# A change to a kernel

A Trainium2 kernel in Tile for eight cores. Each change is traced through the code before it is run; then its result is given, and at the end why.

## The inputs

From the reference program:

~~~python
D_MODEL = 2048
BATCH = 1
SEQ = 512
DEPTH = 1
EPS = 1e-6
HEAD_DIM = 128
GLA_HEADS = 4
GLA_DK = 64
GLA_DV = 128
GLA_GATE_RANK = 16
GLA_TAU = 16.0
GLA_CHUNK = 64
DIL_HEADS = 12
DIL_PATTERNS = ((128, 1), (512, 4), (2048, 16))
ROPE_THETA = 500000.0
ROPE_DIM = HEAD_DIM // 4
MASK_VALUE = -1e30
PEER_HEADS = 8
PEER_NKEYS = 128
PEER_NEXPERTS = PEER_NKEYS * PEER_NKEYS
PEER_QDIM = 256
PEER_TOPK = 16
PEER_TOKEN_BLOCK = 128
GLA_QK_W = GLA_HEADS * GLA_DK
GLA_V_W = GLA_HEADS * GLA_DV
DIL_W = DIL_HEADS * HEAD_DIM
MIX_W = GLA_V_W + DIL_W
IN_SPLITS = (GLA_QK_W, GLA_QK_W, GLA_V_W, GLA_GATE_RANK, GLA_GATE_RANK, GLA_V_W, DIL_W, DIL_W, DIL_W)
IN_W = sum(IN_SPLITS)
kernel_name = 'hybrid_gla_dilated_peer_encoder'
_drawn_inputs = setup_float32
def setup_float32(seed: int = 0) -> dict:
    key = jax.random.key(0)
    ks = jax.random.split(key, 16)
    f32 = jnp.float32
    def nrm(k, shape, scale):
        return jax.random.normal(k, shape, f32) * scale
    def gain(k, shape):
        return 1.0 + 0.02 * jax.random.normal(k, shape, f32)
    L = DEPTH
    return {
        'x': nrm(ks[0], (BATCH, SEQ, D_MODEL), 1.0),
        'norm1_g': gain(ks[1], (L, D_MODEL)),
        'w_in': nrm(ks[2], (L, D_MODEL, IN_W), D_MODEL ** -0.5),
        'gla_up_f': nrm(ks[3], (L, GLA_GATE_RANK, GLA_QK_W), GLA_GATE_RANK ** -0.5),
        'gla_bias_f': nrm(ks[4], (L, GLA_QK_W), 0.1),
        'gla_up_b': nrm(ks[5], (L, GLA_GATE_RANK, GLA_QK_W), GLA_GATE_RANK ** -0.5),
        'gla_bias_b': nrm(ks[6], (L, GLA_QK_W), 0.1),
        'gla_out_g': gain(ks[7], (L, GLA_V_W)),
        'q_norm_g': gain(ks[8], (L, HEAD_DIM)),
        'k_norm_g': gain(ks[9], (L, HEAD_DIM)),
        'w_out': nrm(ks[10], (L, MIX_W, D_MODEL), MIX_W ** -0.5),
        'norm2_g': gain(ks[11], (L, D_MODEL)),
        'peer_w_query': nrm(ks[12], (L, D_MODEL, PEER_HEADS * PEER_QDIM), D_MODEL ** -0.5),
        'peer_sub_keys': nrm(ks[13], (L, PEER_HEADS, 2, PEER_NKEYS, PEER_QDIM // 2), (PEER_QDIM // 2) ** -0.5),
        'peer_down': nrm(ks[14], (L, PEER_NEXPERTS, D_MODEL), D_MODEL ** -0.5),
        'peer_up': nrm(ks[15], (L, PEER_NEXPERTS, D_MODEL), PEER_HEADS ** -0.5),
    }
def setup_float32(seed=0):
    import zlib
    import numpy as np
    out = dict(_drawn_inputs(seed))
    spreads = {}
    factors = {'gla_bias_f': 3.024,
     'gla_bias_b': 2.943,
     'gla_out_g': 12.24,
     'q_norm_g': 6.661,
     'k_norm_g': 5.796,
     'norm2_g': 10.897}
    for name, (base, spread) in spreads.items():
        noise = np.random.default_rng([zlib.crc32(name.encode()), seed]).standard_normal(out[name].shape)
        drawn = base * np.exp(spread * noise) if base else spread * noise
        out[name] = jnp.asarray(drawn.astype(out[name].dtype))
    for name, factor in factors.items():
        out[name] = (out[name] * factor).astype(out[name].dtype)
    return out
def setup_inputs():
    return {k: jnp.asarray(v).astype(jnp.bfloat16) for k, v in setup_float32(0).items()}
~~~

## The kernel

This version passes the check below. Parts that the changes do not touch are left out, as marked.

~~~python
import numpy as np
from concourse import mybir
import concourse.bass as bass
BF, F16, F32 = mybir.dt.bfloat16, mybir.dt.float16, mybir.dt.float32
U16, I32 = mybir.dt.uint16, mybir.dt.int32
AL = mybir.AluOpType
AF = mybir.ActivationFunctionType
AX = mybir.AxisListType
EPS = 1e-6
DBG = []
def input_shard_spec():
    e = ("core_a", "core_b", "hbm")
    return {
        "norm2_g": (None, e),
        "w_out": (None, None, e),
        "peer_w_query": (None, None, e),
        "peer_sub_keys": (None, e, None, None, None),
    }
def _consts():
    a = np.arange(128)
    ident = np.eye(128)
    d = a[:, None] - (np.arange(896)[None, :] - 384)
    c = (abs(d) <= 64) * 1.0 + ((d % 4 == 0) & (abs(d) <= 256)) + (d % 16 == 0)
    T = np.where(c > 0, np.log(np.maximum(c, 1e-9)), -1e30)
# ... lines 25 to 31 left out
    ang = np.arange(512, dtype=np.float32)[:, None] * inv[None, :].astype(np.float32)
    cs = np.concatenate([np.cos(ang), np.sin(ang)], 1).reshape(4, 128, 32).transpose(1, 0, 2).reshape(128, 128)
    iota = np.broadcast_to(np.arange(128)[None], (128, 128))
    band = np.zeros((128, 240))
# ... lines 36 to 38 left out
    dg = np.tile(np.eye(16), (8, 1))
# ... lines 40 to 43 left out
    for S_ in range(8):
        for a_ in range(16):
            perm[a_:128:32, S_, 16 * S_ + a_] = 1
    return perm.reshape(128, 1024).astype(np.float16), c16, np.ascontiguousarray(cs).astype(np.float32), T.astype(np.float32), gla, masks
def kernel(tc, ins, outs):
    nc = tc.nc
    V, S, G, PE = nc.vector, nc.scalar, nc.gpsimd, nc.tensor
    x = ins["x"][0]
    w_in = ins["w_in"][0]
    out = outs[0][0]
    pid = nc.partition_id()
    groups = [list(range(8))]
    cp, c16, ccs, cT, cg, cm = _consts()
    def allx(dst, src, pat, kind):
        with tc.collective(replica_groups=groups, shared_outs=[dst], sems=1) as cc:
            (r,) = cc.sems
            inc = cc.remote_dma_broadcast_einops(dst, src, remote_sem=r, **{kind: pat})
            cc.wait_inc(r, inc, acquire=[dst])
    AG = "R p f -> S p R f"
    AA = "R p S f -> S p R f"
    P = tc.sbuf_pool(name="P", bufs=1)
    PS = tc.psum_pool(name="ps", bufs=8)
    with P as p, PS as ps:
        def bank(shape=(128, 512), dt=F32, name="bk"):
            return ps.tile(list(shape), dt, name=name, tag="b")
        cons = p.tile([128, 512], F16, name="cons")
        id16, iota16, band16, dg16 = cons[:, 0:128], cons[:, 128:256], cons[:, 256:496], cons[:, 496:512]
        ident = p.tile([128, 128], F32, name="ident")
        cs = p.tile([128, 128], F32, name="cs")
        idb = p.tile([128, 128], BF, name="idb")
        mhalf = p.tile([128, 32], F32, name="mhalf")
        V.memset(mhalf[:], -0.5)
        rows = p.tile([16, 128], BF, name="rows")
        rows2 = p.tile([8, 128], BF, name="rows2")
        gcols = p.tile([128, 32], F32, name="gcols")
        rs1 = p.tile([128, 4], F32, name="rs1")
        mixT = p.tile([128, 2, 512], F16, name="mixT")
        wo = p.tile([128, 16, 256], BF, name="wo", tag="wo")
        wq = p.tile([128, 16, 256], BF, name="wq", tag="wq")
        xc = p.tile([128, 4, 256], BF, name="xc", tag="xc")
        keys = p.tile([128, 2, 128], BF, name="keys")
        keysT = p.tile([128, 2, 128], F16, name="keysT")
        wt = [p.tile([128, 16, 512], BF, name=f"dT{i}", tag="wt", bufs=4) for i in range(2)]
        rt = [p.tile([128, 4, 2048], BF, name=f"rt{i}", tag="wt", bufs=4) for i in range(2)]
        V_MULT = AL.mult
        with tc.sbuf_pool(name="E", bufs=1) as e:
            xhT = e.tile([128, 16, 512], BF, name="xhT")
            wA = e.tile([128, 16, 512], BF, name="wA")
            wB = e.tile([128, 16, 288], BF, name="wB")
            X = tc.sbuf_pool(name="X", bufs=1)
            xp = X.__enter__()
            xt = [xp.tile([128, 2048], BF, name=f"xt{i}") for i in range(4)]
# ... lines 96 to 100 left out
            def wload(dst, c0, n):
                nc.sync.dma_start(out=dst, in_=w_in[:, bass.ds(c0, n)].rearrange("(k p) c -> p k c", p=128))
            isd = ((pid >> 1) | (pid >> 2)) & 1
            T = e.tile([128, 896], F32, name="T")
            gc = e.tile([128, 516], F32, name="gc")
            mk = e.tile([128, 2, 128], I32, name="mk")
            ub = e.tile([128, 2, 2, 64], BF, name="ub")
            gq = e.tile([128, 2, 32], BF, name="gq")
            V.memset(ub[:], 0.0)
            for kq in range(4):
                for c0, off, n in ((0, pid * 128 + isd * (pid * 128 + 1056), 128), (128, pid * 128 + 256 + isd * (pid * 128 + 2336), 128), (256, pid * 0 + 1024, 32)):
                    nc.sync.dma_start(out=wB[:, 4 * kq:4 * kq + 4, c0:c0 + n], in_=w_in[512 * kq:512 * kq + 512, bass.ds(off, n)].rearrange("(k p) c -> p k c", p=128))
            for kq in range(4):
                for c0, off in ((0, pid * 256 + 512 + isd * 672), (128, pid * 256 + 640 + isd * 2080)):
                    nc.sync.dma_start(out=wA[:, 4 * kq:4 * kq + 4, c0:c0 + 128], in_=w_in[512 * kq:512 * kq + 512, bass.ds(off, 128)].rearrange("(k p) c -> p k c", p=128))
            nc.sync.dma_start(out=gq[:, 0, :], in_=ins["q_norm_g"][0:1, 0:32].to_broadcast([128, 32]))
            nc.sync.dma_start(out=gq[:, 1, :], in_=ins["k_norm_g"][0:1, 0:32].to_broadcast([128, 32]))
            nc.sync.dma_start(out=cs[:], in_=nc.inline_tensor(ccs, name="c_cs")[:, :])
            wload(wA[:, :, 256:512], pid * 256 + 1056 + isd * 3072, 256)
            for i, n in enumerate(("f", "b")):
                nc.sync.dma_start(out=ub[16 * i:16 * i + 16, :, i, :], in_=ins["gla_up_" + n][0][:, bass.ds((pid & 1) * 128, 128)].rearrange("r (h c) -> r h c", h=2))
                nc.sync.dma_start(out=ub[32:33, :, i, :], in_=ins["gla_bias_" + n][0:1, bass.ds((pid & 1) * 128, 128)].rearrange("r (h c) -> r h c", h=2))
            nc.sync.dma_start(out=rows2[0:2, :], in_=ins["norm2_g"][0].rearrange("(k p) -> k p", p=128))
            nc.sync.dma_start(out=rows2[2:3, :], in_=ins["q_norm_g"][0:1, :])
            nc.sync.dma_start(out=rows2[3:4, :], in_=ins["k_norm_g"][0:1, :])
            nc.sync.dma_start(out=rows2[4:6, :], in_=ins["gla_out_g"][0:1, bass.ds((pid & 1) * 256, 256)].rearrange("o (k p) -> (o k) p", p=128))
            nc.sync.dma_start(out=gc[:], in_=nc.inline_tensor(cg, name="c_g")[:, :])
            nc.sync.dma_start(out=mk[:], in_=nc.inline_tensor(cm, name="c_m")[:, :].rearrange("p (a b) -> p a b", a=2))
            nc.sync.dma_start(out=T[:], in_=nc.inline_tensor(cT, name="c_T")[:, :])
            dn, up = ins["peer_down"][0], ins["peer_up"][0]
            for i in range(2):
                nc.sync.dma_start_transpose(wt[i][:, :, :], dn[bass.ds(pid * 2048 + i * 512, 512), :])
            nc.sync.dma_start(out=wo[:], in_=ins["w_out"][0].rearrange("(k p) c -> p k c", p=128))
            nc.sync.dma_start(out=xc[:], in_=x[:, bass.ds(pid * 256, 256)].rearrange("(n p) c -> p n c", p=128))
            nc.sync.dma_start(out=keys[:], in_=ins["peer_sub_keys"][0, 0].rearrange("c k d -> k c d"))
            def rload(i):
                for q in range(4):
                    nc.sync.dma_start(out=rt[i][:, q, :], in_=dn[bass.ds(pid * 2048 + 1024 + i * 512 + q * 128, 128), :])
            rload(0)
            V.tensor_copy(out=ident[:], in_=id16)
            V.tensor_copy(out=idb[:], in_=id16)
            ss = e.tile([128, 8], F32, name="ss")
            m1 = e.tile([128, 4], F32, name="m1")
            rs = e.tile([128, 16], F32, name="rs")
            xn = [xp.tile([128, 2048], F16, name=f"xn{i}") for i in range(3)]
            gb = bank([128, 32], BF, name="gb")
            PE.transpose(gb[:, 0:16], rows[0:16, :], idb[0:16, 0:16])
            V.tensor_copy(out=gcols[:, 0:16], in_=gb[:, 0:16])
            for tt in range(4):
                for hf in range(2):
                    tb = bank([128, 8, 128], BF, name="tb")
                    for k in range(8):
                        PE.transpose(tb[:, k, :], xt[tt][:, (8 * hf + k) * 128:(8 * hf + k + 1) * 128], idb[:])
                    (S.copy if hf else V.tensor_copy)(out=xhT[:, 8 * hf:8 * hf + 8, tt * 128:(tt + 1) * 128], in_=tb[:])
            w16B, w16A = wB[:].bitcast(F16), wA[:].bitcast(F16)
            for k in range(16):
                (G if k % 4 == 3 else V).tensor_scalar(out=w16B[:, k, :], in0=wB[:, k, :], scalar1=gcols[:, k:k + 1], scalar2=None, op0=AL.mult)
            for tt in range(4):
                if tt % 2 == 0:
                    S.activation(out=xn[tt // 2][:], in_=xt[tt][:], func=AF.Square, accum_out=ss[:, tt:tt + 1])
                else:
                    V.tensor_tensor_reduce(out=xn[2][:], in0=xt[tt][:], in1=xt[tt][:], scale=1.0, scalar=0.0,
                                           op0=AL.mult, op1=AL.add, accum_out=ss[:, tt:tt + 1])
            V.tensor_scalar(out=m1[:], in0=ss[:, 0:4], scalar1=1.0 / 2048, scalar2=EPS, op0=AL.mult, op1=AL.add)
            G.tensor_tensor(out=rs1[:], in0=m1[:], in1=mhalf[:, 0:4], op=AL.pow)
            V.tensor_scalar(out=rs[:, 4:8], in0=m1[:], scalar1=EPS, scalar2=None, op0=AL.mult)
            V.tensor_copy(out=rs[:, 0:4], in_=rs1[:])
            V.tensor_scalar(out=rs[:, 8:12], in0=rs1[:], scalar1=0.125, scalar2=None, op0=AL.mult)
            V.tensor_scalar(out=rs[:, 12:16], in0=rs1[:], scalar1=0.5, scalar2=None, op0=AL.mult)
            for k in range(16):
                V.tensor_scalar(out=w16A[:, k, 0:256], in0=wA[:, k, 0:256], scalar1=gcols[:, k:k + 1], scalar2=None, op0=AL.mult)
            def gain(ks):
                for k in ks:
                    if k % 2:
                        V.tensor_scalar(out=w16A[:, k, 256:512], in0=wA[:, k, 256:512], scalar1=gcols[:, k:k + 1], scalar2=None, op0=AL.mult)
                    else:
                        S.activation(out=w16A[:, k, 256:512], in_=wA[:, k, 256:512], func=AF.Copy, scale=gcols[:, k:k + 1])
            X.__exit__(None, None, None)
            def proj(w, n0, n1):
                acc = [bank(name="acc") for _ in range(4)]
                def step(k):
                    for tt in range(4):
                        PE.matmul(acc[tt][:, 0:n1 - n0], lhsT=xhT[:, k, tt * 128:(tt + 1) * 128], rhs=w[:, k, n0:n1], start=(k == 0), stop=(k == 15))
                def row(tt):
                    for k in range(16):
                        PE.matmul(acc[tt][:, 0:n1 - n0], lhsT=xhT[:, k, tt * 128:(tt + 1) * 128], rhs=w[:, k, n0:n1], start=(k == 0), stop=(k == 15))
                return acc, step, row
            with tc.If(pid < 2) as cmp:
                with tc.manual_schedule():
                    gla(tc, nc, bank, proj, xhT, w16A, w16B, rs, gain, id16, ident, gc, mk, ub, gcols, rows2, idb, mixT, mhalf)
            with cmp.Else():
                with tc.manual_schedule():
                    dil(tc, nc, bank, proj, xhT, w16A, w16B, rs, gain, id16, cs, T, gq, gcols, rows2, idb, mixT, mhalf)
        with tc.sbuf_pool(name="L", bufs=1) as l:
            mx = l.tile([128, 8, 1024], F16, name="mx", tag="mx")
            for i in range(2):
                V.tensor_copy(out=mx[:, i, 0:4], in_=wt[i][:, 15, 508:512])
            allx(mx[:], mixT[:].rearrange("p h t -> p (h t)"), AG, "repeat")
            V.tensor_copy(out=rt[1][:, :, 0:1], in_=mx[:, 0:4, 0:1])
            V.tensor_copy(out=wq[:, 0:4, 0:1], in_=mx[:, 0:4, 0:1])
            rload(1)
            nc.sync.dma_start(out=wq[:], in_=ins["peer_w_query"][0].rearrange("(k p) c -> p k c", p=128))
            wu = wo[:, 0:2, :].rearrange("p a b -> p (a b)")
            def warm(n):
                sb = bank(name="wm")
                for _ in range(n):
                    PE.matmul(sb[:], lhsT=idb[:], rhs=wu, start=True, stop=True)
            def flip(i):
                t = l.tile([128, 16, 512], BF, name=f"dT{2 + i}", tag="gAB"[0:2] + "AB"[i])
                wt.append(t)
                for q in range(4):
                    for hf in range(2):
                        fbk = bank([128, 8, 128], BF, name="fl")
                        for k in range(8):
                            PE.transpose(fbk[:, k, :], rt[i][:, q, (8 * hf + k) * 128:(8 * hf + k + 1) * 128], idb[:])
                        (S.copy if hf else V.tensor_copy)(out=t[:, 8 * hf:8 * hf + 8, q * 128:(q + 1) * 128], in_=fbk[:])
            flip(0)
            x1 = l.tile([128, 4, 256], F32, name="x1")
            s1 = l.tile([128, 4], F32, name="s1")
            V.tensor_scalar(out=s1[:], in0=rs1[:], scalar1=1.0, scalar2=None, op0=AL.min)
            z = l.tile([128, 4, 256], F16, name="z", tag="z")
            zj = l.tile([128, 4, 256], F16, name="zj", tag="z2")
            ymine = l.tile([128, 1032], F16, name="ymine", tag="ym")
            sq = l.tile([128, 4], F32, name="sq")
            yT = bank([128, 2, 512], F16, name="yT")
            kt = bank([128, 2, 128], BF, name="kt")
            for c in range(2):
                PE.transpose(kt[:, c, :], keys[:, c, :], idb[:])
            V.tensor_copy(out=keysT[:], in_=kt[:])
            for tt in range(4):
# ... lines 231 to 236 left out
                if tt > 0:
                    for m in range(2):
                        PE.transpose(yT[:, m, (tt - 1) * 128:tt * 128], z[:, tt - 1, m * 128:(m + 1) * 128], id16)
            for m in range(2):
                PE.transpose(yT[:, m, 384:512], z[:, 3, m * 128:(m + 1) * 128], id16)
            V.tensor_scalar(out=ymine[:, 1024:1028], in0=sq[:], scalar1=1.0 / 256, scalar2=None, op0=AL.mult)
            V.scalar_tensor_tensor(out=ymine[:, 1028:1032], in0=sq[:], scalar=1.0 / 256, in1=ymine[:, 1024:1028], op0=AL.mult, op1=AL.subtract)
            V.tensor_scalar(out=ymine[:, 0:512], in0=yT[:, 0, :], scalar1=gcols[:, 16:17], scalar2=None, op0=AL.mult)
            S.activation(out=ymine[:, 512:1024], in_=yT[:, 1, :], func=AF.Copy, scale=gcols[:, 17:18])
            ya = l.tile([128, 8, 1032], F16, name="ya", tag="ya")
            allx(ya[:], ymine[:], AG, "repeat")
# ... lines 248 to 250 left out
            def upload(i):
                u = p.tile([128, 4, 2048], BF, name=f"up{i}", tag="wt", bufs=4)
                upt[i] = u
                V.tensor_copy(out=u[:, :, 0:1], in_=(ijg[:, 0, 0:4].unsqueeze(2) if i < 2 else ya[:, 0:4, 0:1]))
                for q in range(4):
                    e0 = i * 512 + q * 128
                    nc.sync.dma_start(out=u[:, q, :], in_=up[bass.ds(pid * 2048 + e0, 128), :])
            upload(2)
            upload(3)
            rho = l.tile([128, 4], F32, name="rho")
            sqa = l.tile([128, 8, 4], F32, name="sqa")
            s2 = l.tile([128, 4], F32, name="s2")
# ... lines 263 to 266 left out
            V.scalar_tensor_tensor(out=rho[:], in0=rho[:], scalar=1.0 / 8, in1=s2[:], op0=AL.mult, op1=AL.add)
            G.tensor_tensor(out=rho[:], in0=rho[:], in1=mhalf[:, 0:4], op=AL.pow)
            qT = l.tile([128, 2, 512], F16, name="qT", tag="ym")
            sc = l.tile([128, 4, 2, 128], F32, name="sc", tag="sc")
            rhob = l.tile([128, 512], F32, name="rhob", tag="z2")
# ... lines 272 to 289 left out
            act = [l.tile([128, 384], F16, name=f"act{i}") for i in range(16)]
            def down(n):
                i = (n + 8) % 16
                db = bank(name="db")
                for k in range(16):
                    PE.matmul(db[:, 0:384], lhsT=wt[i // 4][:, k, (i % 4) * 128:(i % 4) * 128 + 128], rhs=ya[:, k // 2, (k % 2) * 512:(k % 2) * 512 + 384], start=(k == 0), stop=(k == 15))
                S.activation(out=act[i][:], in_=db[:, 0:384], func=AF.Gelu_apprx_tanh)
            ms = tc.manual_schedule()
            ms.__enter__()
            v16 = l.tile([128, 4, 2, 16], F32, name="v16")
            i16 = l.tile([128, 4, 2, 16], U16, name="i16")
            cand = l.tile([128, 4, 256], F32, name="cand", tag="cand")
            bs = l.tile([128, 4, 16], F32, name="bs")
            bp = l.tile([128, 4, 16], U16, name="bp")
            gd = l.tile([128, 4, 16], F32, name="gd")
            gs = l.tile([128, 4], F32, name="gs")
            ij = l.tile([128, 2, 4, 16], U16, name="ij")
            ijf = l.tile([128, 2, 4, 16], F16, name="ijf")
            i16f = l.tile([128, 4, 2, 16], F16, name="i16f")
            sel = l.tile([128, 4, 16], F32, name="sel")
            pay = l.tile([128, 4, 96], F16, name="pay")
            pm = l.tile([128, 8, 48], F16, name="pm")
            pm3 = l.tile([128, 8, 16], F16, name="pm3")
# ... lines 313 to 315 left out
            cmx = l.tile([128, 16, 32], F16, name="cmx")
            G.memset(cmx[:], 0.0)
            perm = p.tile([128, 8, 128], F16, name="perm", tag="xc")
            nc.sync.dma_start(out=perm[:], in_=nc.inline_tensor(cp, name="c_p")[:, :].rearrange("p (a b) -> p a b", a=8))
            def top16(vals, idx, src):
                V.max(out=vals[:, 0:8], in_=src)
                V.max_index(out=idx[:, 0:8], in_max=vals[:, 0:8], in_values=src)
                V.match_replace(out=src, in_to_replace=vals[:, 0:8], in_values=src, imm_value=-1e30)
                V.max(out=vals[:, 8:16], in_=src)
                V.max_index(out=idx[:, 8:16], in_max=vals[:, 8:16], in_values=src)
            def topk(tt):
                for m in range(2):
                    top16(v16[:, tt, m, :], i16[:, tt, m, :], sc[:, tt, m, :])
                V.tensor_tensor(out=cand[:, tt, :].rearrange("p (a b) -> p a b", b=16),
                                in0=v16[:, tt, 0, :].unsqueeze(2).to_broadcast([128, 16, 16]),
                                in1=v16[:, tt, 1, :].unsqueeze(1).to_broadcast([128, 16, 16]), op=AL.add)
                top16(bs[:, tt, :], bp[:, tt, :], cand[:, tt, :])
            def decode(t0, t1):
# ... lines 334 to 342 left out
                for m in range(2):
                    oh = l.tile([128, 64, 16], F16, name="oh", tag="z", bufs=1)
# ... lines 345 to 355 left out
            iota8 = l.tile([128, 128, 8], F16, name="iota8", tag="z2")
# ... lines 357 to 359 left out
            yrep = l.tile([128, 8, 2, 8, 16], F16, name="yrep", tag="gr")
            for m in range(2):
                G.tensor_copy(out=yrep[:, :, m], in_=ya[:, :, bass.ds(pid * 16 + (m * 512 + 384), 16)].unsqueeze(2).to_broadcast([128, 8, 8, 16]))
            for i in range(3):
                down(i)
            pT = bank([128, 128], F16, name="pT3")
            PE.transpose(pT[0:96, :], pay[:, 3, :], id16)
            V.tensor_copy(out=pm3[0:96], in_=pT[0:96, :].rearrange("p (s a) -> p s a", a=16))
            pr3 = l.tile([128, 8, 16], F16, name="pr3")
            allx(pr3[:], pm3[:], AA, "rearrange")
            gpy = l.tile([128, 8192], F16, name="gpy", tag="mx")
            ybig = gpy[:, 6144:8192]
            for c in range(4):
                yp = bank([128, 4, 128], name="yp")
                for k in range(4):
                    kk = 4 * c + k
                    PE.matmul(yp[:, k, :], lhsT=yrep[:, kk // 2, kk % 2].rearrange("p r a -> p (r a)"), rhs=id16, start=True, stop=True)
                S.copy(out=ybig[:, c * 512:(c + 1) * 512], in_=yp[:].rearrange("p a b -> p (a b)"))
            down(3)
            topk(0)
            px = bank([128, 96], name="px")
            PE.matmul(px[:], lhsT=pr3[0:96].rearrange("p r a -> p (r a)"), rhs=id16[0:96, 0:96], start=True, stop=True)
            gat = l.tile([128, 96], F32, name="gat")
            idx = l.tile([128, 16], I32, name="idx")
            V.tensor_copy(out=gat[:], in_=px[:])
            V.scalar_tensor_tensor(out=idx[:], in0=gat[:, 0:16], scalar=128.0, in1=gat[:, 32:48], op0=AL.mult, op1=AL.add)
            pre = l.tile([128, 16], F32, name="pre")
            gel = l.tile([128, 16], F32, name="gel")
            gD, ugs = {}, {}
            def fetch(g):
                gt4 = l.tile([128, 4, 2048], BF, name="gt4", tag="gA" + "AB"[g % 2])
                for a in range(4 * g, 4 * g + 4):
                    gD[a] = gt4[:, a % 4, :]
                    G.indirect_dma_start(gD[a], None, dn, bass.IndirectOffsetOnAxis(ap=idx[:, a:a + 1], axis=0))
            def dots(g, lo=0, hi=4):
                for a in range(4 * g + lo, 4 * g + hi):
                    pv = gD[a].bitcast(F16)
                    V.tensor_tensor(out=pv, in0=gD[a], in1=ybig, op=AL.mult)
                    S.activation(out=pv, in_=pv, func=AF.Copy, accum_out=pre[:, a:a + 1])
            def gate(g):
                gs4 = slice(4 * g, 4 * g + 4)
                S.activation(out=gel[:, gs4], in_=pre[:, gs4], func=AF.Gelu_apprx_tanh)
                V.tensor_tensor(out=gel[:, gs4], in0=gel[:, gs4], in1=gat[:, 64 + 4 * g:68 + 4 * g], op=AL.mult)
                V.tensor_tensor(out=cmx[:, gs4, 0:16], in0=dg16.unsqueeze(1).to_broadcast([128, 4, 16]), in1=gel[:, gs4].unsqueeze(2).to_broadcast([128, 4, 16]), op=AL.mult)
            def rows_up(g):
                ut = [p.tile([128, 2, 2048], BF, name="ug" + t, tag=t) for t in ("wo", "wq")]
                ugs[g] = [ut[n // 2][:, n % 2, :] for n in range(4)]
                if g > 0:
                    rows_up2(g, 0, 4)
            def rows_up2(g, lo, hi):
                for n in range(lo, hi):
                    G.indirect_dma_start(ugs[g][n], None, up, bass.IndirectOffsetOnAxis(ap=idx[:, 4 * g + n:4 * g + n + 1], axis=0))
            fetch(0)
# ... lines 413 to 419 left out
            for tt in range(3):
                PE.transpose(pT[0:96, tt * 128:(tt + 1) * 128], pay[:, tt, :], id16)
            V.tensor_copy(out=pm[0:96].rearrange("p s (t a) -> p t s a", a=16), in_=pT[0:96, :].rearrange("p (t s a) -> p t s a", s=8, a=16))
            pr = l.tile([128, 8, 48], F16, name="pr")
            allx(pr[:], pm[:], AA, "rearrange")
            rows_up(0)
            rows_up2(0, 0, 2)
            dots(0, 0, 2)
            down(11)
            xb = [bank([128, 48], F32, name="xb") for _ in range(3)]
            for q in range(3):
                for r in range(8):
                    PE.matmul(xb[q][:], lhsT=band16[32 * q:32 * q + 16, 112 - 16 * r:240 - 16 * r], rhs=pr[32 * q:32 * q + 16, r, :], start=(r == 0), stop=(r == 7))
            ijg = l.tile([128, 3, 48], F16, name="ijg")
            for q in range(3):
                V.tensor_copy(out=ijg[:, q, :], in_=xb[q][:])
            upload(0)
            gm = gpy[:, 0:6144].rearrange("p (t s i a) -> p t s i a", t=3, s=8, i=16)
            gr = l.tile([128, 3, 8, 256], F16, name="gr", tag="gr")
            def gtok(q):
                o2 = [l.tile([128, 128, 8], F16, name="oh2", tag=((("ym", "z") if q % 2 else ("oi", "oj"))[n])) for n in range(2)]
                for n in (1, 0):
                    V.tensor_tensor(out=o2[n][:], in0=iota8[:], in1=ijg[:, n, q * 8:q * 8 + 8].unsqueeze(1).to_broadcast([128, 128, 8]), op=AL.is_equal)
                V.tensor_tensor(out=o2[0][:], in0=o2[0][:], in1=ijg[:, 2, q * 8:q * 8 + 8].unsqueeze(1).to_broadcast([128, 128, 8]), op=AL.mult)
                for hf in range(2):
                    gk = bank([128, 4, 128], F32, name="gk")
                    for a in range(4):
                        t = 4 * hf + a
                        PE.matmul(gk[:, a, :], lhsT=o2[1][:, :, t], rhs=o2[0][:, :, t], start=True, stop=True)
                    a0 = q % 2 * 8 + 4 * hf
                    S.copy(out=gm[:, q // 2, :, :, a0:a0 + 4].rearrange("p s i a -> p a (s i)"), in_=gk[:])
            def gx(t):
                allx(gr[:, t], gm[:, t].rearrange("p s i a -> p s (i a)"), AA, "rearrange")
            def cmul(tt):
                grv = gr[:, tt].rearrange("p r (i a) -> p i r a", a=16)
                for i in range(16):
                    av = act[i][:, tt * 128:(tt + 1) * 128].rearrange("p (r a) -> p r a", a=16)
                    V.tensor_tensor(out=av, in0=av, in1=grv[:, i], op=AL.mult)
            down(12)
            gtok(0)
            gtok(1)
            gx(0)
            rows_up2(0, 2, 4)
            down(13)
            gtok(2)
            gtok(3)
            gx(1)
            down(14)
            gtok(4)
            gtok(5)
            gx(2)
            dots(0, 2, 4)
            fetch(2)
            down(15)
            upload(1)
            cmul(0)
            gate(0)
            dots(1)
            po2 = gpy[:, 0:4096].rearrange("p (n f) -> p n f", n=2)
            xch = l.tile([128, 4, 8, 256], F16, name="xch", tag="ya")
            pq2 = xch[:, 0:2]
            oa2 = xch[:, 2:4].bitcast(BF)
            def finish(tt, n):
                fb = bank(name="fb")
                for r in range(8):
                    PE.matmul(fb[:, 0:256], lhsT=(perm[:, r, :] if tt == 3 else id16), rhs=pq2[:, n % 2, r, :], start=(r == 0), stop=(r == 7))
                om = l.tile([128, 256], BF, name="om", tag="om", bufs=2)
                V.tensor_tensor(out=om[:], in0=fb[:, 0:256], in1=x1[:, tt, :], op=AL.add)
                oa = oa2[:, n % 2]
                allx(oa, om[:], AG, "repeat")
                nc.sync.dma_start(out=out[tt * 128:(tt + 1) * 128, :], in_=oa.rearrange("p r f -> p (r f)"))
            def tail(h, ph):
                fb = bank(name="fb")
                for r in range(8):
                    PE.matmul(fb[:, 0:128], lhsT=id16, rhs=ph[:, r, :], start=(r == 0), stop=(r == 7))
                om = l.tile([128, 256], BF, name="om", tag="om", bufs=2)
                V.tensor_tensor(out=om[:, 0:128], in0=fb[:, 0:128], in1=x1[:, 2, h * 128:(h + 1) * 128], op=AL.add)
                oa = oa2[:, 1].rearrange("p r f -> p (r f)")[:, h * 1024:(h + 1) * 1024].rearrange("p (r f) -> p r f", r=8)
                allx(oa, om[:, 0:128], AG, "repeat")
                nc.sync.dma_start(out=out[256:384, :].rearrange("p (r h f) -> p h r f", h=2, r=8)[:, h], in_=oa)
            def send(n):
                allx(pq2[:, n % 2], po2[:, n % 2].rearrange("p (s f) -> p s f", s=8), AA, "rearrange")
            gbk = [bank(name="gb") for _ in range(4)]
            def gup(g):
                for c in range(4):
                    for q in range(4):
                        PE.matmul(gbk[c][32 * q:32 * q + 32, :], lhsT=cmx[:, 4 * g + q, :], rhs=ugs[g][q][:, c * 512:(c + 1) * 512], start=(g == 0), stop=(g == 3))
            ub = [bank(name="ub") for _ in range(4)]
            def mm0(n, c):
                i = (n + 8) % 16
                PE.matmul(ub[c][:], lhsT=act[i][:, 0:128], rhs=upt[i // 4][:, i % 4, c * 512:(c + 1) * 512], start=(n == 0), stop=(n == 15))
            for i in range(12):
                for c in range(4):
                    mm0(i, c)
                if i == 7:
                    gup(0)
                    rows_up(1)
                    fetch(3)
            cmul(1)
            for c in range(4):
                for i in range(12, 16):
                    mm0(i, c)
                V.tensor_copy(out=po2[:, 0, c * 512:(c + 1) * 512], in_=ub[c][:])
            send(0)
            gate(1)
            dots(2)
            dots(3)
            gate(2)
            for c in range(4):
                ub = bank(name="ub")
                for i in range(16):
                    PE.matmul(ub[:], lhsT=act[i][:, 128:256], rhs=upt[i // 4][:, i % 4, c * 512:(c + 1) * 512], start=(i == 0), stop=(i == 15))
                V.tensor_copy(out=po2[:, 1, c * 512:(c + 1) * 512], in_=ub[:])
                if c == 0:
                    gup(1)
                    rows_up(2)
                if c == 1:
                    gate(3)
                    finish(0, 0)
                if c == 3:
                    gup(2)
                    rows_up(3)
            send(1)
            cmul(2)
            pv2 = [po2[:, 1, h * 1024:(h + 1) * 1024] for h in range(2)]
            for c in range(4):
                ub = bank(name="ub")
                h, j = c // 2, c % 2
                for i in range(16):
                    PE.matmul(ub[:], lhsT=act[i][:, 256:384], rhs=upt[i // 4][:, i % 4, :].rearrange("p (s h f) -> p h s f", s=8, h=2)[:, h, 4 * j:4 * j + 4, :], start=(i == 0), stop=(i == 15))
                if c == 0:
                    finish(1, 1)
                if c == 1:
                    gup(3)
                    for cc in range(4):
                        (S.copy if cc % 2 else V.tensor_copy)(out=po2[:, 0, cc * 512:(cc + 1) * 512], in_=gbk[cc][:])
                    send(2)
                if c == 2:
                    finish(3, 2)
                (S.copy if c % 2 else V.tensor_copy)(out=pv2[h][:, j * 512:(j + 1) * 512], in_=ub[:])
                if c % 2 == 1:
                    ph = pq2[:, 1].rearrange("p r f -> p (r f)")[:, h * 1024:(h + 1) * 1024].rearrange("p (r f) -> p r f", r=8)
                    allx(ph, pv2[h].rearrange("p (s f) -> p s f", s=8), AA, "rearrange")
                    if h == 1:
                        tail(0, pha)
                        tail(1, ph)
                    pha = ph
            ms.__exit__(None, None, None)
def dil(tc, nc, bank, proj, xhT, wA, wB, rs, gain, id16, cs, T, gq, gcols, rows2, idb, mixT, mhalf):
    V, S, G, PE = nc.vector, nc.scalar, nc.gpsimd, nc.tensor
    with tc.sbuf_pool(name="D", bufs=1) as d:
        tab = d.tile([128, 2, 4, 4, 16], F32, name="tab")
        csv = cs.rearrange("p (t c) -> p t c", c=32)
        for q in range(2):
            for n, (go, co) in enumerate(((0, 0), (16, 16), (16, 0), (0, 16))):
                G.tensor_tensor(out=tab[:, q, n], in0=csv[:, :, co:co + 16], in1=gq[:, q, go:go + 16].unsqueeze(1).to_broadcast([128, 4, 16]), op=AL.mult)
        v = d.tile([128, 4, 256], F16, name="v")
        gp = d.tile([128, 2], F32, name="gp")
        qn = [d.tile([128, 4, 2, 128], F16, name=f"qn{h}") for h in range(2)]
        ss = d.tile([128, 2, 2, 4], F32, name="ss2")
        qkT = d.tile([128, 2, 2, 512], F16, name="qkT")
        pT = [d.tile([128, 4, 512], F16, name=f"pT{h}") for h in range(2)]
        mxx = d.tile([128, 8, 4], F32, name="mxx")
        acc, tbs, pps = {}, {}, {}
        def row(n, w, c0, tt):
            if tt % 2 == 0:
                acc[n, tt // 2] = bank([128, 2, 256], name="acc")
            for k in range(16):
                PE.matmul(acc[n, tt // 2][:, tt % 2, :], lhsT=xhT[:, k, tt * 128:(tt + 1) * 128], rhs=w[:, k, c0:c0 + 256], start=(k == 0), stop=(k == 15))
        def parts(h, pr):
            if h == 0:
                return [(j, j + 1, accs[2 * pr + j][:, 0:256].unsqueeze(1)) for j in range(2)]
            return [(0, 2, acc[h, pr][:])]
        def norm(h, pr):
            sqj = d.tile([128, 4, 128], F32, name="sqj", tag="sqj", bufs=2)
            sq2 = sqj[:].rearrange("p (t b) e -> p t (b e)", t=2)
            for j0, j1, a in parts(h, pr):
                S.activation(out=sq2[:, j0:j1], in_=a, func=AF.Square)
            sv = ss[:, h, pr, :]
            V.tensor_reduce(out=sv, in_=sqj[:], axis=AX.X, op=AL.add)
            V.scalar_tensor_tensor(out=sv.rearrange("p (t q) -> p t q", t=2), in0=sv.rearrange("p (t q) -> p t q", t=2), scalar=1.0 / 128, in1=rs[:, 4 + 2 * pr:6 + 2 * pr].unsqueeze(2).to_broadcast([128, 2, 2]), op0=AL.mult, op1=AL.add)
            G.tensor_tensor(out=sv, in0=sv, in1=mhalf[:, 0:4], op=AL.pow)
        def rope(h, pr):
            sv = ss[:, h, pr, :]
# ... lines 604 to 609 left out
            r = [d.tile([128, 2, 2, 16], F32, name=f"r{n}", tag=f"r{n}", bufs=2) for n in range(4)]
# ... lines 611 to 614 left out
        def flipqk(h, pr):
            if pr == 0:
                tbs[h] = bank([128, 2, 512], F16, name="tb2")
            for tt in (2 * pr, 2 * pr + 1):
                for q in range(2):
                    PE.transpose(tbs[h][:, q, tt * 128:(tt + 1) * 128], qn[h][:, tt, q, :], id16)
        def evac(h):
            V.tensor_scalar(out=qkT[:, 0, h, :], in0=tbs[h][:, 0, :], scalar1=gp[:, 0:1], scalar2=None, op0=AL.mult)
            S.activation(out=qkT[:, 1, h, :], in_=tbs[h][:, 1, :], func=AF.Copy, scale=gp[:, 1:2])
        sbs = {}
        def mm(i):
            h, qt = i // 4, i % 4
            sbs[i] = sb = bank(name="sb2")
            PE.matmul(sb[:], lhsT=qkT[:, 0, h, qt * 128:(qt + 1) * 128], rhs=qkT[:, 1, h, :], start=True, stop=True)
        def soft(i):
            sb, qt = sbs[i], i % 4
            s = d.tile([128, 512], F32, name="s", tag="s", bufs=4)
            V.tensor_tensor_reduce(out=s[:], in0=sb[:], in1=T[:, 384 - 128 * qt:896 - 128 * qt], scale=1.0, scalar=-3e38, op0=AL.add, op1=AL.max, accum_out=mxx[:, i, 0:1])
            V.tensor_scalar(out=mxx[:, i, 1:2], in0=mxx[:, i, 0:1], scalar1=-1.0, scalar2=None, op0=AL.mult)
            pps[i] = d.tile([128, 512], F16, name="pp", tag="pp", bufs=6)
            S.activation(out=pps[i][:], in_=s[:], func=AF.Exp, bias=mxx[:, i, 1:2], accum_out=mxx[:, i, 2:3])
        def trans(i):
            h, qt = i // 4, i % 4
            pp = pps[i]
            V.reciprocal(out=mxx[:, i, 3:4], in_=mxx[:, i, 2:3])
            V.tensor_scalar(out=pp[:], in0=pp[:], scalar1=mxx[:, i, 3:4], scalar2=None, op0=AL.mult)
            tb = bank([128, 4, 128], F16, name="tb3")
            for k in range(4):
                PE.transpose(tb[:, k, :], pp[:, k * 128:(k + 1) * 128], id16)
            S.copy(out=pT[h][:, :, qt * 128:(qt + 1) * 128], in_=tb[:])
        def pv(h):
            ob = bank(name="ob")
            for k in range(4):
                PE.matmul(ob[:], lhsT=v[:, k, h * 128:(h + 1) * 128], rhs=pT[h][:, k, :], start=(k == 0), stop=(k == 3))
            V.tensor_copy(out=mixT[:, h, :], in_=ob[:])
        def vout(pr):
            for j in range(2):
                tt = 2 * pr + j
                S.activation(out=v[:, tt, :], in_=acc[2, pr][:, j, :], func=AF.Copy, scale=rs[:, tt:tt + 1])
        accs, step, _ = proj(wB, 0, 256)
        for k in range(16):
            step(k)
# ... lines 657 to 665 left out
        gb2 = bank([128, 32], BF, name="gb2")
        PE.transpose(gb2[:, 0:6], rows2[0:6, :], idb[0:6, 0:6])
        V.tensor_copy(out=gcols[:, 16:22], in_=gb2[:, 0:6])
        V.tensor_scalar(out=gp[:, 0:1], in0=gcols[:, 18:19], scalar1=128 ** -0.5, scalar2=None, op0=AL.mult)
        V.tensor_copy(out=gp[:, 1:2], in_=gcols[:, 19:20])
        V.memset(gp[0:32, 0:1], 128 ** -0.5)
        V.memset(gp[0:32, 1:2], 1.0)
        gain(range(16))
        evac(0)
        norm(1, 0)
# ... lines 676 to 714 left out
def gla(tc, nc, bank, proj, xhT, wA, wB, rs, gain, id16, ident, gc, mk, ub, gcols, rows2, idb, mixT, mhalf):
    V, S, G, PE = nc.vector, nc.scalar, nc.gpsimd, nc.tensor
    with tc.sbuf_pool(name="Gl", bufs=1) as d:
        og = d.tile([128, 2], F32, name="og")
        v = d.tile([128, 4, 256], F16, name="v")
        sr = d.tile([128, 4, 256], F16, name="sr")
        q = d.tile([128, 4, 128], F32, name="q")
        k = d.tile([128, 4, 128], F32, name="k")
        gd = d.tile([128, 4, 32], F16, name="gd")
        gdT = d.tile([128, 512], F16, name="gdT")
        PT = d.tile([128, 4, 2, 128], F16, name="PT")
        st = d.tile([128, 2, 8, 128], F16, name="st")
# ... lines 727 to 731 left out
        stR = d.tile([128, 8, 2, 128], F16, name="stR")
        G.memset(stR[:, 0], 0.0)
        acc, step, row = proj(wB, 0, 288)
        for n in range(16):
            step(n)
        for tt in range(4):
            V.tensor_scalar(out=gd[:, tt, :], in0=acc[tt][:, 256:288], scalar1=rs[:, tt:tt + 1], scalar2=None, op0=AL.mult)
        for tt in range(4):
            S.activation(out=q[:, tt, :], in_=acc[tt][:, 0:128], func=AF.Copy, scale=rs[:, 8 + tt:9 + tt])
            V.tensor_scalar(out=k[:, tt, :], in0=acc[tt][:, 128:256], scalar1=rs[:, tt:tt + 1], scalar2=None, op0=AL.mult)
        bk = {}
        def vrow(n, c0, tt):
            if tt % 2 == 0:
                bk[n, tt // 2] = bank([128, 2, 256], name="vr")
            for kk in range(16):
                PE.matmul(bk[n, tt // 2][:, tt % 2, :], lhsT=xhT[:, kk, tt * 128:(tt + 1) * 128], rhs=wA[:, kk, c0:c0 + 256], start=(kk == 0), stop=(kk == 15))
        def vout(pr):
            for j in range(2):
                tt = 2 * pr + j
                V.tensor_scalar(out=v[:, tt, :], in0=bk[0, pr][:, j, :], scalar1=rs[:, tt:tt + 1], scalar2=None, op0=AL.mult)
        vrow(0, 0, 0)
        gt = bank([128, 512], F16, name="gt")
        for tt in range(4):
            PE.transpose(gt[0:32, tt * 128:(tt + 1) * 128], gd[:, tt, :], id16)
        V.tensor_copy(out=gdT[0:32, :], in_=gt[0:32, :])
        gain(range(8))
        vrow(0, 0, 1)
        la = d.tile([128, 4, 256], F32, name="la")
# ... lines 760 to 766 left out
        ab = d.tile([128, 2, 2, 256], F32, name="ab")
# ... lines 768 to 772 left out
        for t2 in range(2):
            V.scalar_tensor_tensor(out=la[:, 2 * t2:2 * t2 + 2, :].rearrange("p t c -> p (t c)"), in0=lbs[t2][:].rearrange("p t c -> p (t c)"), scalar=0.0, in1=ab[:, t2].rearrange("p t c -> p (t c)"), op0=AL.min, op1=AL.subtract)
        gain(range(8, 16))
        vrow(0, 0, 2)
        vrow(0, 0, 3)
# ... lines 778 to 780 left out
        qT = d.tile([128, 2, 512], F32, name="qT")
        kT = d.tile([128, 2, 512], F32, name="kT")
        q16 = d.tile([128, 2, 512], F16, name="q16")
        kst = d.tile([128, 4, 2, 2, 64], F16, name="kst")
        eb = d.tile([128, 4, 3, 2, 2, 64], F32, name="eb")
        f3 = "p h d c -> p (h d c)"
        qi = d.tile([128, 4, 2, 2, 64], F32, name="qi")
        ki = d.tile([128, 4, 2, 2, 64], F32, name="ki")
# ... lines 789 to 801 left out
        th = d.tile([128, 4, 256], F32, name="th")
        def silu(tt):
            rb = bk[1, tt // 2][:, tt % 2, :]
            S.activation(out=th[:, tt, :], in_=rb, func=AF.Tanh, scale=rs[:, 12 + tt:13 + tt])
            V.scalar_tensor_tensor(out=sr[:, tt, :], in0=th[:, tt, :], scalar=1.0, in1=rb, op0=AL.add, op1=AL.mult)
        cum(0)
        cum(1)
        gb2 = bank([128, 32], BF, name="gb2")
        PE.transpose(gb2[:, 0:6], rows2[0:6, :], idb[0:6, 0:6])
        V.tensor_copy(out=gcols[:, 16:22], in_=gb2[:, 0:6])
        V.tensor_scalar(out=og[:], in0=gcols[:, 20:22], scalar1=0.5, scalar2=None, op0=AL.mult)
        vrow(1, 256, 1)
        silu(0)
# ... lines 815 to 817 left out
        def flip(tt):
            tb = bank([128, 4, 128], F32, name="tbq")
            for h in range(2):
                PE.transpose(tb[:, h, :], qi[:, tt, h].rearrange("p d c -> p (d c)"), ident[:])
                PE.transpose(tb[:, 2 + h, :], ki[:, tt, h].rearrange("p d c -> p (d c)"), ident[:])
            V.tensor_copy(out=qT[:, :, tt * 128:(tt + 1) * 128], in_=tb[:, 0:2, :])
            S.copy(out=kT[:, :, tt * 128:(tt + 1) * 128], in_=tb[:, 2:4, :])
            S.copy(out=q16[:, :, tt * 128:(tt + 1) * 128], in_=tb[:, 0:2, :])
        def intra(tt):
            for dd in range(2):
                sb = bank([128, 2, 128], F32, name="sbg")
                for h in range(2):
                    PE.matmul(sb[:, h, :], lhsT=kT[dd * 64:dd * 64 + 64, h, tt * 128:(tt + 1) * 128], rhs=qT[dd * 64:dd * 64 + 64, h, tt * 128:(tt + 1) * 128], start=True, stop=True)
                V.copy_predicated(out=PT[:, tt], mask=mk[:, dd, :].unsqueeze(1).to_broadcast([128, 2, 128]), data=sb[:])
        def scan(n):
            for h in range(2):
                V.scalar_tensor_tensor(out=stR[:, n + 1, h, :], in0=stR[:, n, h, :], scalar=dec[:, h, n:n + 1], in1=ibs[h, n % 2][:, n // 2, :], op0=AL.mult, op1=AL.add)
            G.tensor_copy(out=st[0:64, :, n + 1, :], in_=stR[0:64, n + 1])
            S.copy(out=st[64:128, :, 6 - n, :], in_=stR[64:128, n + 1])
# ... lines 837 to 843 left out
        dec = d.tile([128, 2, 8], F32, name="dec")
# ... lines 845 to 870 left out
        on = d.tile([128, 4, 2, 128], F16, name="on")
        so = d.tile([128, 4, 2], F32, name="so")
        obs = []
        def outp(tt):
            ob = bank([128, 2, 128], F32, name="obg")
            obs.append(ob)
            for h in range(2):
                PE.matmul(ob[:, h, :], lhsT=PT[:, tt, h, :], rhs=v[:, tt, h * 128:(h + 1) * 128], start=True, stop=False)
                for j in range(2):
                    n = 2 * tt + j
                    PE.matmul(ob[64 * j:64 * j + 64, h, :], lhsT=q16[:, h, n * 64:n * 64 + 64], rhs=st[:, h, n, :], start=False, stop=True)
            for h in range(2):
                oj = d.tile([128, 128], F32, name="oj2", tag="oj2", bufs=4)
                S.activation(out=oj[:], in_=ob[:, h, :], func=AF.Square, accum_out=so[:, tt, h:h + 1])
        def factor(pr):
            sp = so[:, 2 * pr:2 * pr + 2, :]
            V.tensor_scalar(out=sp, in0=sp, scalar1=1.0 / 128, scalar2=EPS, op0=AL.mult, op1=AL.add)
            sf = sp.rearrange("p t h -> p (t h)")
            G.tensor_tensor(out=sf, in0=sf, in1=mhalf[:, 0:4], op=AL.pow)
        def scale(pr):
            sp = so[:, 2 * pr:2 * pr + 2, :]
            V.tensor_tensor(out=sp, in0=sp, in1=rs[:, 2 * pr:2 * pr + 2].unsqueeze(2).to_broadcast([128, 2, 2]), op=AL.mult)
            for h in range(2):
                for tt in (2 * pr, 2 * pr + 1):
                    V.scalar_tensor_tensor(out=on[:, tt, h, :], in0=obs[tt][:, h, :], scalar=so[:, tt, h:h + 1], in1=sr[:, tt, h * 128:(h + 1) * 128], op0=AL.mult, op1=AL.mult)
# ... lines 896 to 906 left out
        for h in range(2):
            tb = bank([128, 512], F16, name="tbo")
            for tt in range(4):
                PE.transpose(tb[:, tt * 128:(tt + 1) * 128], on[:, tt, h, :], id16)
            if h:
                S.activation(out=mixT[:, h, :], in_=tb[:], func=AF.Copy, scale=og[:, h:h + 1])
            else:
                V.tensor_scalar(out=mixT[:, h, :], in0=tb[:], scalar1=og[:, h:h + 1], scalar2=None, op0=AL.mult)
~~~

## The check

Each version is built for the chip and then run in the instruction-level simulator with its race detector on. The run must end, and the outputs must be finite and agree with the reference within bounds. A version can fail by a data race, a semaphore race, a deadlock, NaN or inf, wrong values, a read of memory that it has not written, or a refusal by the build. The simulator fills memory that was never written with NaN and refuses most reads of bytes that still belong to an earlier tile. Tile gives a tile its slot at its first write; tiles of one tag take their slots in the order in which the code first writes them, while other ready work may be reordered; a deadlock over slots is found when the kernel is built.

## Change 1, to the kernel above

~~~diff
--- before.py
+++ after.py
@@ -185,12 +185,12 @@
                     for k in range(16):
                         PE.matmul(acc[tt][:, 0:n1 - n0], lhsT=xhT[:, k, tt * 128:(tt + 1) * 128], rhs=w[:, k, n0:n1], start=(k == 0), stop=(k == 15))
                 return acc, step, row
-            with tc.If(pid < 2) as cmp:
+            with tc.If(pid > 1) as cmp:
+                with tc.manual_schedule():
+                    dil(tc, nc, bank, proj, xhT, w16A, w16B, rs, gain, id16, cs, T, gq, gcols, rows2, idb, mixT, mhalf)
+            with cmp.Else():
                 with tc.manual_schedule():
                     gla(tc, nc, bank, proj, xhT, w16A, w16B, rs, gain, id16, ident, gc, mk, ub, gcols, rows2, idb, mixT, mhalf)
-            with cmp.Else():
-                with tc.manual_schedule():
-                    dil(tc, nc, bank, proj, xhT, w16A, w16B, rs, gain, id16, cs, T, gq, gcols, rows2, idb, mixT, mhalf)
         with tc.sbuf_pool(name="L", bufs=1) as l:
             mx = l.tile([128, 8, 1024], F16, name="mx", tag="mx")
             for i in range(2):
@@ -468,11 +468,11 @@
             gtok(4)
             gtok(5)
             gx(2)
+            cmul(0)
             dots(0, 2, 4)
             fetch(2)
             down(15)
             upload(1)
-            cmul(0)
             gate(0)
             dots(1)
             po2 = gpy[:, 0:4096].rearrange("p (n f) -> p n f", n=2)
@@ -534,12 +534,12 @@
                     gup(1)
                     rows_up(2)
                 if c == 1:
-                    gate(3)
                     finish(0, 0)
                 if c == 3:
                     gup(2)
                     rows_up(3)
             send(1)
+            gate(3)
             cmul(2)
             pv2 = [po2[:, 1, h * 1024:(h + 1) * 1024] for h in range(2)]
             for c in range(4):
@@ -556,12 +556,12 @@
                     send(2)
                 if c == 2:
                     finish(3, 2)
+                    tail(0, pha)
                 (S.copy if c % 2 else V.tensor_copy)(out=pv2[h][:, j * 512:(j + 1) * 512], in_=ub[:])
                 if c % 2 == 1:
                     ph = pq2[:, 1].rearrange("p r f -> p (r f)")[:, h * 1024:(h + 1) * 1024].rearrange("p (r f) -> p r f", r=8)
                     allx(ph, pv2[h].rearrange("p (s f) -> p s f", s=8), AA, "rearrange")
                     if h == 1:
-                        tail(0, pha)
                         tail(1, ph)
                     pha = ph
             ms.__exit__(None, None, None)
~~~

### Trace

1. The hunks in order.
 - Hunk 1 swaps the branches: `If(pid > 1)` runs `dil`, and `Else` runs `gla`.
 - Hunk 2 moves `cmul(0)` above `dots(0, 2, 4)`, `fetch(2)`, `down(15)` and `upload(1)`. It touches `act[0..15][:, 0:128]` and `gr[:, 0]`.
 - Hunk 3 moves `gate(3)` from c == 1 of the second up pass to after `send(1)`. It touches `pre`, `gel` and `cmx[:, 12:16]`.
 - Hunk 4 moves `tail(0, pha)` from the end of c == 3 to c == 2, after `finish(3, 2)`. It touches one bank named "fb", one "om" slot, half of `oa2[:, 1]`, and `out[256:384]`.

2. Hunk 1: does any core take another branch? pid is an integer 0..7. Before, 0 and 1 ran `gla` and 2..7 ran `dil`. With `pid > 1`, 2..7 run `dil` and 0 and 1 run `gla`. Both calls carry the same arguments as before, each still inside its own `tc.manual_schedule()`, and `Else` directly follows its `If`. The partition is identical; nothing in the printed bodies depends on which arm is traced first, and each opens its own pool ("D" or "Gl") and closes it.

3. Hunk 2: which `act` tiles exist when `cmul(0)` is reached? `down(n)` sets `i = (n + 8) % 16` and ends in `S.activation(out=act[i][:], in_=db[:, 0:384], func=AF.Gelu_apprx_tanh)`. By hand:
 - n = 0 gives act[8]; n = 3 gives act[11]; n = 7 gives act[15]; n = 8 gives act[0].
 - n = 11 gives act[3]; n = 12 gives act[4]; n = 13 gives act[5]; n = 14 gives act[6].
 - n = 15 gives (15 + 8) % 16 = 7, so act[7].
 The printed calls before the new position are 0, 1, 2, 3, 11, 12, 13 and 14. Lines 413 to 419 are left out and presumably hold 4..10.

4. What does `cmul(0)` touch? `for i in range(16)` forms `av = act[i][:, 0:128]` rearranged, then `V.tensor_tensor(out=av, in0=av, in1=grv[:, i], op=AL.mult)`. Trip i = 0 reads act[0], from down(8). Trip i = 6 reads act[6], written by down(14). Trip i = 7 reads act[7], whose writer `down(15)` now stands four lines below. Trip 15 reads act[15], from down(7).

5. Could another line fill act[7] first? The list is created by `l.tile([128, 384], F16, name=f"act{i}")`, each under its own name with no memset. The printed code writes `act` only in `down` and in `cmul`. A hidden second down(15) would make the kept `down(15)` redundant, and nothing printed suggests one.

6. Could the scheduler move down(15) ahead? The section lies inside `ms = tc.manual_schedule()`. Even without it, dependencies follow the order in which the code issues accesses: the multiply comes first and the activation becomes a later write of the same bytes. The later write is made to wait for the multiply, so no schedule gives the multiply a valid act[7]. The multiply's own in-place output is the tile's first write, and its `in0` is fetched before it lands. The bytes are therefore fresh memory or leftovers of an earlier tile.

7. What follows if that read were tolerated? down(15) would overwrite act[7] with plain gelu values, and `mm0(15, c)`, also i = 7, would use columns 0:128 without the `gr` gate. Output for token tile 0 would be wrong, but this comes after the bad read.

8. Hunk 2, other operand: `gr[:, 0]` is filled by `gx(0)`, whose collective acquires `dst` and is issued before the move. This operand is sound.

9. Hunk 3: are `pre[:, 12:16]` and `cmx` ready? `dots(3)` precedes the second up pass, so `pre` is written. The consumer `gup(3)` is at c == 1 of the third pass, after the new place of `gate(3)`. `gup(1)` and `gup(2)` read slots 4:8 and 8:12 only. This move is clean.

10. Hunk 4: is `pha` bound at c == 2? At c == 1 the block `c % 2 == 1` runs with h = 0, issues `allx(ph, ...)` and sets `pha = ph`. At c == 2 the name holds the h = 0 half of `pq2[:, 1]`. The h = 1 exchange at c == 3 writes the other 1024 columns. `finish(1, 1)` used `pq2[:, 1]` and `oa2[:, 1]` at c == 0, earlier in code; `finish(3, 2)` uses index 0. The "om" tag has two slots and each tile is last read by its own `allx`. Every core issues these collectives in the same order. No fault appears.

11. Weighing: hunks 1, 3 and 4 close. Hunk 2 leaves the i = 7 multiply reading a tile with no earlier writer, certain on every schedule and on every core. A read of unwritten memory is expected to be reported first; NaN on the way is the near alternative, and wrong values come later still.

Verdict before the run: it reads memory that it has not written, or goes out of bounds (chance of passing: 3 in 100).

### Result

The version read memory that it had not written, or went out of bounds.

~~~text
concourse.bass_interp.WorkerFailure: Worker process crashed during simulation: 3 (exit code 1), 4 (exit code 1), 5 (exit code 1), 6 (exit code 1), 7 (exit code 1), 8 (exit code 1)
Worker 3 raised RuntimeError: Attempt to read data for sbuf tensor act7_1762 (id: 145) accessed memory that's potentially conflicting with
- pp_678 (line 634, id: 80)
(The other workers' errors are in this exception's `raised`, and on stderr.)
~~~

## Trying a fix

Step 4 found this fault: `cmul(0)` reads act[7] before `down(15)`, its only printed writer. The message's act7_1762 (id 145) is that tile, and pp_678 (line 634, id 80) is the earlier softmax tile whose bytes still lie there. The repair puts `down(15)` ahead of `cmul(0)`.

~~~diff
--- before.py
+++ after.py
@@ -469,8 +469,8 @@
             gtok(5)
             gx(2)
-            cmul(0)
             dots(0, 2, 4)
             fetch(2)
             down(15)
+            cmul(0)
             upload(1)
             gate(0)
~~~

With `down(15)` first, all sixteen `act` tiles are written before `cmul(0)` multiplies them, and its products still precede every `mm0`. The call now stands one line above its original place, before `upload(1)`, which touches `ijg` and an "up" tile but no `act` or `gr`. The remaining risk lies in the moved `gate(3)` and `tail(0, pha)`: a bank or "om" slot in another order, or a race on a half of `oa2[:, 1]` that the crash hid. Steps 9 and 10 found none. Chance of passing: 80 in 100.

The patched version passed the check.

The run confirms that act[7] must be filled before `cmul(0)` reads it; the patched version was not run on a chip. The patch cures the fault. It gives up the move above `dots(0, 2, 4)` and `fetch(2)`; raising `down(15)` instead would keep that, untried. "its only printed writer" is false: `cmul` also writes it through `out=av`. The other hunks passed together, none alone.

## Why change 1 failed

Dependencies follow the order in which the code issues its accesses, so a later write cannot feed an earlier read. Before the change, `down(15)` stood ahead of `cmul(0)`, and that order alone protected the multiply.

By the code, a chip would be harmed (not run): the stale product is overwritten by plain gelu values, and `mm0(15, c)` then lacks the `gr` factor, so token tile 0 comes out wrong.

The trace in hindsight. The forecast was right, by the right cause; steps 3, 4 and 6 decided it. Step 4 miscounts a distance: `down(15)` stands three lines below the moved `cmul(0)`, after `dots(0, 2, 4)` and `fetch(2)`, not four. The slip does not touch the argument. Step 3 leaned on left-out lines for `down(4)` to `down(10)`, saying "presumably"; the patched version's pass supports that, since its `cmul(0)` reads those tiles too. Step 6 left fresh memory or leftovers open; the message settles leftovers for worker 3. Step 11's "on every core" holds for the code order, but the message lists six workers, 3 to 8, and shows nothing of the other two. The branch swap, the `gate(3)` move and the early `tail(0, pha)` are not touched by the repair, so the patched version still has them and passes the check.

To carry over. When a loop over many tiles is moved earlier past one of their producers, work out each producer's real tile index, here `(n + 8) % 16`, and confirm that every tile the loop reads is already written.
